# A change to a kernel

A Trainium2 kernel in Tile. Each change is traced through the code before it is run; then its result is given, and at the end why.

## The inputs

From the reference program:

~~~python
D_MODEL = 1024
BATCH = 1
SEQ = 512
DEPTH = 1
CHUNK = 64
QBLK = 128
MEM_LEN = 256
EPS = 1e-6
POOL_WIDTH = D_MODEL // 4
POOL_GROUPS = 4
POOL_GDIM = POOL_WIDTH // POOL_GROUPS
POOL_WINDOWS = (2, 4, 8, 16)
RWKV_WIDTH = D_MODEL // 4
RWKV_HEAD = 64
RWKV_HEADS = RWKV_WIDTH // RWKV_HEAD
D_DECAY_LORA = 64
D_AAA_LORA = 64
D_GATE_LORA = 128
RWKV_COLS = 3 * RWKV_WIDTH + D_DECAY_LORA + D_AAA_LORA + D_GATE_LORA
RWKV_SPLITS = tuple(int(i) for i in np.cumsum(
    [RWKV_WIDTH, RWKV_WIDTH, RWKV_WIDTH, D_DECAY_LORA, D_AAA_LORA]))
RWKV_GN_EPS = 64e-5
DIFF_WIDTH = D_MODEL // 2
DIFF_HEADS = 4
DIFF_VDIM = DIFF_WIDTH // DIFF_HEADS
DIFF_QK = DIFF_VDIM // 2
DIFF_COLS = 3 * DIFF_WIDTH
P_IN = POOL_WIDTH + RWKV_COLS + DIFF_COLS
XA_HEADS = 4
XA_HEAD = D_MODEL // XA_HEADS
D_FF = 2816
CONV_W = 3
kernel_name = "hybrid_pool_rwkv7_diffattn_streaming_encoder"
F32 = jnp.float32
~~~

The reference program's inputs, by name, type and shape:

~~~text
x: float32 [1, 512, 1024]
mem: float32 [1, 256, 1024]
mix_norm_g: float32 [1, 1024]
w_in: float32 [1, 1024, 2816]
pool_w: float32 [1, 4, 64, 64]
pool_scale: float32 [1, 256]
rwkv_mu: float32 [1, 1024]
rwkv_w0: float32 [1, 256]
rwkv_w2: float32 [1, 64, 256]
rwkv_a0: float32 [1, 256]
rwkv_a2: float32 [1, 64, 256]
rwkv_g2: float32 [1, 128, 256]
rwkv_k_k: float32 [1, 256]
rwkv_k_a: float32 [1, 256]
rwkv_r_k: float32 [1, 4, 64]
rwkv_ln_w: float32 [1, 256]
rwkv_ln_b: float32 [1, 256]
diff_q_norm: float32 [1, 2, 64]
diff_k_norm: float32 [1, 2, 64]
diff_lq1: float32 [1, 64]
diff_lk1: float32 [1, 64]
diff_lq2: float32 [1, 64]
diff_lk2: float32 [1, 64]
diff_subln: float32 [1, 128]
w_out: float32 [1, 1024, 1024]
xa_norm_g: float32 [1, 1024]
mem_norm_g: float32 [1, 1024]
xa_wq: float32 [1, 1024, 1024]
xa_wk: float32 [1, 1024, 1024]
xa_wv: float32 [1, 1024, 1024]
xa_wo: float32 [1, 1024, 1024]
xa_q_norm: float32 [1, 256]
xa_k_norm: float32 [1, 256]
ffn_norm_g: float32 [1, 1024]
ffn_w_up: float32 [1, 1024, 5632]
ffn_conv_w: float32 [1, 3, 2816]
ffn_conv_b: float32 [1, 2816]
ffn_w_down: float32 [1, 2816, 1024]
~~~

## The kernel

This version passes the check below. Parts that the changes do not touch are left out, as marked.

~~~python
import math
from contextlib import ExitStack
import numpy as np
import concourse.bass as bass
import concourse.tile as tile
from concourse import mybir
from concourse._compat import with_exitstack
F32 = mybir.dt.float32
F32R = mybir.dt.float32r
AF = mybir.ActivationFunctionType
ALU = mybir.AluOpType
AX = mybir.AxisListType
P = 128
S = 512
D = 1024
NK = D // P
M = 256
H = 4
C = 64
NC = S // C
FF = 2816
NF = FF // P
EPS = 1e-6
GN_EPS = 64e-5
CDEC = math.exp(-0.5)
LAMBDA_INIT = 0.8 - 0.6 * math.exp(0.0)
NEG = -1e30
_PCOLS = [("mix_norm_g", 8), ("xa_norm_g", 8), ("mem_norm_g", 8), ("ffn_norm_g", 8),
          ("rwkv_mu", 8), ("rwkv_w0", 2), ("rwkv_a0", 2), ("rwkv_k_k", 2), ("rwkv_k_a", 2),
          ("rwkv_r_k", 2), ("rwkv_ln_w", 2), ("rwkv_ln_b", 2), ("pool_scale", 2),
          ("diff_q_norm", 1), ("diff_k_norm", 1), ("diff_subln", 1), ("xa_q_norm", 2),
          ("xa_k_norm", 2), ("ffn_conv_w", 66), ("ffn_conv_b", 22)]
PC, _o = {}, 0
for _n, _w in _PCOLS:
    PC[_n] = _o
    _o += _w
NPC = _o
MC = {"pool_w": 0, "wa2": 256, "g2": 512, "lqk": 768}
NMC = 768 + 256
CC = {"ident": 0, "mask": 128, "bones": 256, "ones": 384, "cnt": 512, "invw": 544}
NCC = 546
# ... lines 42 to 58 left out
def _pack(inputs):
    I = {k: np.asarray(v) for k, v in inputs.items()}
    f = {k: v[0] for k, v in I.items()}
    cols = []
    for n, w in _PCOLS:
        cols.append(f[n].reshape(w, P).T)
    pvec = np.concatenate(cols, 1)
    z64 = np.zeros((64, 64), np.float32)
    pw = f["pool_w"]
    pool = [np.block([[pw[2 * i], z64], [z64, pw[2 * i + 1]]]) for i in range(2)]
    wa2 = np.concatenate([f["rwkv_w2"], f["rwkv_a2"]], 0)
    lqk = np.concatenate([f["diff_lq1"], f["diff_lk1"], f["diff_lq2"], f["diff_lk2"]])
    pmat = np.concatenate(pool + [wa2, f["rwkv_g2"], np.tile(lqk[None], (P, 1))], 1)
    def fgroup(w, c0, ko):
        g = w[:, c0:c0 + 256].reshape(-1, P, 256)[list(ko)].transpose(1, 0, 2)
        return [g[:, 0:4].reshape(P, 1024), g[:, 4:8].reshape(P, 1024)]
    def tgroup(w):
        g = w.reshape(-1, P, 512).transpose(1, 0, 2)
        return [g[:, 2 * i:2 * i + 2].reshape(P, 1024) for i in range(g.shape[1] // 2)]
    def fpair(w, c0, c1, ko):
        a, b = fgroup(w, c0, ko), fgroup(w, c1, ko)
        return [a[0], b[0], a[1], b[1]]
    std = tuple(range(8))
    u = []
    wi = f["w_in"]
    for c0 in (1024, 256, 512, 768):
        u += fgroup(wi, c0, std)
    qk = [np.concatenate([wi[:, 1280 + c:1536 + c], wi[:, 1792 + c:2048 + c]], 1) for c in (0, 256)]
    one = lambda us: [[x] for x in us]
    kv = [fgroup(f[w], c0, std) for w in ("xa_wk", "xa_wv") for c0 in range(0, 1024, 256)]
    mix = {"A": one(tgroup(qk[0])), "V": one(tgroup(wi[:, 2304:2816])), "B": one(tgroup(qk[1])),
           "z": one(fgroup(wi, 0, std)),
           "K": kv}
    for name in MIX:
        if name in mix:
            u += mix[name].pop(0)
    for w, ko in ((f["w_out"], std), (f["xa_wq"], std), (f["xa_wo"], std)):
        u += fpair(w, 0, 256, ko) + fpair(w, 512, 768, ko)
    for g in range(11):
        u += fpair(f["ffn_w_up"], g * 256, FF + g * 256, std)
    wd = f["ffn_w_down"].reshape(NF, P, D).transpose(1, 0, 2)
    for gp in range(2):
        for q in range(5):
            for g in range(2):
                c0 = gp * 512 + g * 256
                u.append(wd[:, 4 * q:4 * q + 4, c0:c0 + 256].reshape(P, 1024))
        e = wd[:, 20:22, gp * 512:gp * 512 + 512].reshape(P, 2, 2, 256).transpose(0, 2, 1, 3)
        u.append(e.reshape(P, 1024))
    wpack = np.stack(u, 0)
    cst, bias = _consts()
    return {
        "xt": np.ascontiguousarray(I["x"][0].T),
        "memt": np.ascontiguousarray(I["mem"][0].T),
        "wp": np.ascontiguousarray(wpack),
        "pvec": np.ascontiguousarray(pvec),
        "pmat": np.ascontiguousarray(pmat),
        "cst": cst,
        "bias": bias,
    }
WCFG = (3, 3, 5, 5, 2)
WENG = ((1, 3, "AG"), (8, 24, "AG"))
TB = {"xh": 8, "xl": 9, "d": 16, "r": 18, "t": 5, "b": 5, "p": 4, "kv": 9}
WARM = 8
XS, LAG = 4, 3
MIX = ("iiiAViiVAiiAiAVVtjztqsyuBsjsyjsoajcBzoamconBpucjpmmBucmuccqKsqscqcsgKskkososoKseogKkfs1Ken"
       "ossoKfsKxensofKooxfxxfk2fnefxwxfxwwwwxwww1H2QQQQRSQST1RT2STSQQQRSOTOSTORO21TOSOTSTXOOXXXXX"
       "XXN")
class _Weights:
    def __init__(self, tc, pool, wp, ahead, nraw, nhi, nlo, parts=1):
        self.tc, self.nc, self.pool, self.wp = tc, tc.nc, pool, wp
        self.ahead, self.nraw, self.nhi, self.nlo, self.parts = ahead, nraw, nhi, nlo, parts
        self.n = wp.shape[0]
        self.next = self.used = 0
        self.got = {}
    def engines(self, i):
        for a, b, e in WENG:
            if a <= i < b:
                return e
        return "AV"
    def load(self):
        nc, m = self.nc, 1024 // self.parts
        i, j = divmod(self.next, self.parts)
        with self.tc.high_priority():
            raw = self.pool.tile([P, m], F32, name=f"wr{i}_{j}", tag="wraw", bufs=self.nraw)
            hi = self.pool.tile([P, m], F32R, name=f"wh{i}_{j}", tag="whi", bufs=self.nhi)
            lo = self.pool.tile([P, m], F32R, name=f"wl{i}_{j}", tag="wlo", bufs=self.nlo)
            eh, el = self.engines(i)
            dma = nc.sync.dma_start(raw, self.wp[i, :, j * m:(j + 1) * m]).ins
            if eh == "A":
                nc.scalar.activation(hi, raw, AF.Copy)
            else:
                nc.vector.tensor_copy(hi, raw)
            (nc.vector if el == "V" else nc.gpsimd).tensor_tensor(
                lo, raw, hi.bitcast(F32), ALU.subtract)
        self.got.setdefault(i, []).append((hi, lo))
        self.next += 1
        return dma
    def ensure(self, upto):
        while self.next < (min(upto, self.n - 1) + 1) * self.parts:
            self.load()
    def get(self, width):
        i = self.used
        self.used += 1
        self.ensure(i + self.ahead)
        return [(h[:, c:c + width], l[:, c:c + width]) for h, l in self.got.pop(i)
                for c in range(0, h.shape[1], width)]
@with_exitstack
def trunk_body(ctx: ExitStack, tc: tile.TileContext, A):
    nc = tc.nc
    xt, memt, outT = A["xt"], A["memt"], A["out"]
    cp = ctx.enter_context(tc.tile_pool(name="cp", bufs=1))
    sb = ctx.enter_context(tc.tile_pool(name="sb", bufs=1))
    pp = ctx.enter_context(tc.tile_pool(name="pp", bufs=1, space=bass.MemoryType.PSUM))
    cnt = [0]
    def slot(tag, bufs, shape=(P, 512), dt=F32, nm=None):
        cnt[0] += 1
        return sb.tile(list(shape), dt, name=f"{nm or tag}_{cnt[0]}", tag=tag, bufs=bufs)
    def xh(dt=F32R, shape=(P, 512)):
        return slot("xh", TB["xh"], shape, dt)
    def xl(dt=F32R, shape=(P, 512)):
        return slot("xl", TB["xl"], shape, dt)
    def dsl(dt=F32, shape=(P, 512)):
        return slot("d", TB["d"], shape, dt)
    def rs(dt=F32, shape=(P, 512)):
        return slot("r", TB["r"], shape, dt)
    def ts(dt=F32, shape=(P, 512)):
        return slot("t", TB["t"], shape, dt)
    def bs(dt=F32, shape=(P, 1024)):
        return slot("b", TB["b"], shape, dt)
    def pslot(dt=F32R, shape=(P, 512)):
        return slot("p", TB["p"], shape, dt)
    def kvs(dt=F32, shape=(P, 512)):
        return slot("kv", TB["kv"], shape, dt)
    def small(role, shape, bufs=4):
        return slot("s_" + role, bufs, shape)
    def ps(tag, nm=None):
        cnt[0] += 1
        if tag in ("a0", "a1"):
            return pp.tile([P, 512], F32, name=f"{nm or 'ps'}_{cnt[0]}", tag=tag, bufs=1)
        return pp.tile([P, 512], F32, name=f"{nm or 'ps'}_{cnt[0]}", tag=tag, bufs=2)
    def pr(nm=None):
        return ps("pr", nm)
    def pd(nm=None):
        return ps("pd", nm)
    pre_el = []
    V, G, ACT, PE = nc.vector, nc.gpsimd, nc.scalar, nc.tensor
    mm = PE.matmul
    wz = cp.tile([P, 512], mybir.dt.bfloat16, name="wz")
    G.memset(wz, 0.0)
    pt = ps("pr", "warm")
    for _ in range(WARM):
        mm(pt, wz[:, 0:P], wz, start=True, stop=True)
    W = _Weights(tc, sb, A["wp"], *WCFG)
    pv = cp.tile([P, NPC], F32, name="pv")
    cs = cp.tile([P, NCC], F32, name="cs")
    pm = cp.tile([P, NMC], F32, name="pm")
    def pcol(n, i=0):
        return pv[:, PC[n] + i:PC[n] + i + 1]
    pre_sig = nc.scalar.preload_act_table_set("sigmoid_and_others")
    def after(ins, earlier):
        tc.add_manual_dep(ins, earlier.name, mybir.DependencyInfo(
            mybir.DependencyClass.NoSync, mybir.DependencyReason.DATA), reason="table order")
    xraw, xn, order = [], [], []
    for k in range(NK):
        with tc.high_priority():
            t = rs()
            order.append(nc.sync.dma_start(t, xt[k * P:(k + 1) * P, :]).ins)
        xraw.append(t)
        if k == 0:
            with tc.high_priority():
                order.append(nc.sync.dma_start(pv, A["pvec"]).ins)
        if k in (0, 2, 4, 6):
            order.append(W.load())
    for _ in range(2):
        order.append(W.load())
    with tc.high_priority():
        order.append(nc.sync.dma_start(cs, A["cst"]).ins)
    for _ in range(2):
        order.append(W.load())
    with tc.high_priority():
        order.append(nc.sync.dma_start(pm, A["pmat"]).ins)
    for a, b in zip(order, order[1:]):
        after(b, a)
    def cc(n, w=P):
        return cs[:, CC[n]:CC[n] + w]
    ident, ones = cc("ident"), cc("ones")
    mhalf = cp.tile([P, 32], F32, name="mhalf")
    G.memset(mhalf, -0.5)
    epst = cp.tile([P, 2], F32, name="epst")
    G.memset(epst[:, 0:1], EPS)
    G.memset(epst[:, 1:2], GN_EPS)
    def split(src, dhi, dlo, scale=None):
        if scale is None:
            ins = ACT.activation(dhi, src, AF.Copy)
            V.tensor_tensor(dlo, src, dhi.bitcast(F32), ALU.subtract)
        else:
            ins = ACT.activation(dhi, src, AF.Copy, scale=scale)
            V.scalar_tensor_tensor(dlo, src, scale, dhi.bitcast(F32), ALU.mult, ALU.subtract)
        return ins.ins
    sig_ins, el_ins = [], []
    def act_sg(*a, **k):
        sig_ins.append(ACT.activation(*a, **k).ins)
    def act_el(*a, **k):
        with tc.issue_after(pre_el[0]):
            el_ins.append(ACT.activation(*a, **k).ins)
    def mm3(out, lh, ll, rh, rl, start, stop):
        mm(out, lh, rh, start=start, stop=False)
        mm(out, lh, rl, start=False, stop=False)
        mm(out, ll, rh, start=False, stop=stop)
    def funit(pts, acts, ks, first, last):
        w = W.get(256)
        n = len(ks)
        order = ([(c, j) for c in range(2) for j in range(n)] if last
                 else [(c, j) for j in range(n) for c in range(2)])
        for c, j in order:
            ah, al = acts[ks[j]]
            sl = slice(c * P, (c + 1) * P)
            mm3(pts[c][:, 0:ah.shape[1]], w[j][0][:, sl], w[j][1][:, sl], ah, al,
                first and j == 0, last and j == n - 1)
    flip = [0]
    def fgroup(acts, evac, ks=tuple(range(8))):
        flip[0] ^= 1
        pts = [ps("a0"), ps("a1")] if flip[0] else [ps("b"), ps("b")]
        funit(pts, acts, ks[0:4], True, False)
        funit(pts, acts, ks[4:8], False, True)
        for c in range(2):
            evac(c, pts[c])
    def tgroup(acts, nt, evac):
        pts = []
        def step(u):
            if u == 0:
                pts.extend(ps(t) for t in ("a0", "a1", "b", "b"))
            w = W.get(512)
            for t in range(nt):
                for j in range(2):
                    k = 2 * u + j
                    ah, al = acts[k]
                    sl = slice(t * P, (t + 1) * P)
                    mm3(pts[t], ah[:, sl], al[:, sl], w[j][0], w[j][1], k == 0, k == 7)
            if u == 3:
                for t in range(nt):
                    evac(t, pts[t])
        return [lambda u=u: step(u) for u in range(4)]
    def sumsq(tiles, n, alloc, eng=V, behind=()):
        tot = None
        for k, t in enumerate(tiles):
            sq = alloc(F32, (P, n))
            ins = ACT.activation(sq, t, AF.Square).ins
            if behind:
                after(ins, behind[k])
            if tot is None:
                tot = sq
            else:
                eng.tensor_tensor(tot, tot, sq, ALU.add)
        return tot
    def colsum(tot, n, tag="pr"):
        pt = ps(tag, "colsum")
        for i in range(n // P):
            mm(pt[:, 2 * i:2 * i + 2], tot[:, i * P:(i + 1) * P], ones[:, 0:2],
               start=True, stop=True)
        return pt.rearrange("p (i two) -> p i two", two=2)[:, 0:n // P, 0]
    def rstd_cols(tot, n, nm, tag="pr"):
        nt = n // P
        ms = cp.tile([P, nt], F32, name=f"{nm}_ms")
        V.tensor_scalar(ms, colsum(tot, n, tag), 1.0 / D, EPS, ALU.mult, ALU.add)
        r = cp.tile([P, nt], F32, name=f"{nm}_rstd")
        G.tensor_tensor(r, ms, mhalf[:, 0:nt], ALU.pow)
        return r
    def bcast_cols(r, n, dst):
        nt = n // P
        pt = pr("bc")
        dg = kvs(F32, (P, nt, P))
        V.tensor_tensor(dg, ident.unsqueeze(1).to_broadcast([P, nt, P]),
                        r.unsqueeze(2).to_broadcast([P, nt, P]), ALU.mult)
        mm(pt[:, 0:n], ones, dg.rearrange("p t q -> p (t q)"), start=True, stop=True)
        ACT.activation(dst, pt[:, 0:n], AF.Copy)
    his = []
    for k in range(NK):
        hi, lo = xh(), xl()
        his.append(split(xraw[k], hi, lo, pcol("mix_norm_g", k)))
        xn.append((hi, lo))
    his = [his[min(k + LAG, NK - 1)] for k in range(NK)]
    xtot, xtot2 = sumsq(xraw[0:XS], S, rs, G, his[0:XS]), sumsq(xraw[XS:], S, rs, V, his[XS:])
    V.tensor_tensor(xtot, xtot, xtot2, ALU.add)
    with tc.high_priority():
        rstd_x = rstd_cols(xtot, S, "x")
        rbx = slot("rb", 1)
        bcast_cols(rstd_x, S, rbx)
    rs2 = cp.tile([P, 4], F32, name="rs2")
    V.scalar_tensor_tensor(rs2, rstd_x, 1.0 / 64, rstd_x, ALU.mult, ALU.mult)
    def shiftmix(pt, mi, dst):
        zb = kvs()
        V.tensor_tensor(zb, pt, rbx, ALU.mult)
        d = kvs()
        G.tensor_tensor(d[:, 1:S], zb[:, 0:S - 1], zb[:, 1:S], ALU.subtract)
        G.tensor_scalar(d[:, 0:1], zb[:, 0:1], -1.0, None, ALU.mult)
        V.scalar_tensor_tensor(dst, d, pcol("rwkv_mu", mi), zb, ALU.mult, ALU.add)
    def r3(a):
        return a.rearrange("p (c t) -> p c t", t=C)
    RA = [bs(F32, (P, NC, 128)) for _ in range(2)]
    VT = [rs() for _ in range(2)]
    KB = [bs(F32, (P, NC, 128)) for _ in range(2)]
    zr, zk = [None, None], [None, None]
    lora = {}
    def ev_lora(c, pt):
        t = rs()
        shiftmix(pt, 6 + c, t)
        if c == 0:
            act_sg(t[0:64], t[0:64], AF.Tanh)
            lora["wa"] = t
        else:
            sg = rs()
            act_sg(sg, t, AF.Sigmoid)
            lora["g"] = sg
    def ev_r(c, pt):
        zr[c] = rs()
        shiftmix(pt, c, zr[c])
    fgroup(xn, ev_lora)
    fgroup(xn, ev_r)
    pcum, pinv, av = [], [], []
    pend = cp.tile([P, 2, NC], F32, name="pend")
    wa2 = pm[:, MC["wa2"]:MC["wa2"] + 256]
    for p in range(2):
        cl = slice(p * P, (p + 1) * P)
        pt = pr("ua")
        mm(pt, wa2[64:128, cl], lora["wa"][64:128], start=True, stop=True)
        a = rs()
        act_sg(a, pt, AF.Sigmoid, bias=pcol("rwkv_a0", p))
        av.append(a)
    scan = kvs()
    G.memset(scan, 1.0)
    G.memset(r3(scan)[:, :, 0:1], 0.0)
    sw = []
    for p in range(2):
        cl = slice(p * P, (p + 1) * P)
        pt = pr("uw")
        mm(pt, wa2[0:64, cl], lora["wa"][0:64], start=True, stop=True)
        s = kvs()
        act_sg(s, pt, AF.Sigmoid, bias=pcol("rwkv_w0", p))
        sw.append(s)
    pre_el.append(nc.scalar.preload_act_table_set("natural_log_exp_and_others").ins)
    for i in sig_ins:
        after(pre_el[0], i)
    for p in range(2):
        cum = kvs()
        V.tensor_tensor_scan(cum, scan, sw[p], 0.0, ALU.mult, ALU.add)
        pb = rs()
        act_el(pb, cum, AF.Exp, scale=-CDEC)
        G.tensor_copy(pend[:, p], r3(pb)[:, :, C - 1])
        pi = rs()
        act_el(pi, cum, AF.Exp, scale=CDEC)
        V.tensor_tensor(RA[p][:, :, 0:64], r3(zr[p]), r3(pb), ALU.mult)
        pcum.append(pb)
        pinv.append(pi)
    def ev_k(c, pt):
        zk[c] = rs()
        shiftmix(pt, 2 + c, zk[c])
    def ev_v(c, pt):
        shiftmix(pt, 4 + c, VT[c])
    fgroup(xn, ev_k)
    fgroup(xn, ev_v)
    def tr_rows(dst, q, src):
        pt = pd("tr")
        pv4 = pt.rearrange("p (c h t) -> p c h t", c=2, h=2)
        n = dst.shape[0]
        for c in range(2):
            for p in range(2):
                PE.transpose(pv4[0:n, c, p, :], src(p, 2 * q + c), ident)
        ACT.activation(dst.rearrange("p c h t -> p (c h t)"), pt[0:n], AF.Copy)
    AV = [rs(F32, (P, 2, H, 64)) for _ in range(4)]
    def v_tr():
        for q in range(4):
            tr_rows(AV[q][64:128], q, lambda p, cg: VT[p][:, cg * C:(cg + 1) * C])
    bonus = []
    for p in range(2):
        sq = kvs()
        ACT.activation(sq, zk[p], AF.Square, scale=pcol("rwkv_k_k", p))
        pt = pr("kkn")
        mm(pt, cc("bones"), sq, start=True, stop=True)
        iv = kvs()
        V.tensor_scalar(iv, pt, 1e-24, None, ALU.max)
        act_el(iv, iv, AF.Ln)
        act_el(iv, iv, AF.Exp, scale=-0.5)
        kk = rs()
        V.scalar_tensor_tensor(kk, zk[p], pcol("rwkv_k_k", p), iv, ALU.mult, ALU.mult)
        V.scalar_tensor_tensor(RA[p][:, :, 65:128], r3(kk)[:, :, 1:C], -1.0,
                               r3(pcum[p])[:, :, 0:C - 1], ALU.mult, ALU.mult)
        G.tensor_scalar(RA[p][:, :, 64:65], r3(kk)[:, :, 0:1], -1.0, None, ALU.mult)
        V.tensor_tensor(kk, kk, av[p], ALU.mult)
        V.tensor_tensor(KB[p][:, :, 0:64], r3(kk), r3(pinv[p]), ALU.mult)
        k2 = kvs()
        V.tensor_scalar(k2, av[p], 1.0, pcol("rwkv_k_a", p), ALU.subtract, ALU.mult)
        V.scalar_tensor_tensor(k2, k2, 1.0, zk[p], ALU.add, ALU.mult)
        V.tensor_tensor(KB[p][:, :, 64:128], r3(k2), r3(pinv[p]), ALU.mult)
        rk = kvs()
        G.tensor_tensor(rk, zr[p], k2, ALU.mult)
        bo = slot("bones_rk", 2, (P, P))
        G.tensor_scalar(bo, cc("bones"), pcol("rwkv_r_k", p), None, ALU.mult)
        pt = pr("bonus")
        mm(pt, bo, rk, start=True, stop=True)
        bv = rs()
        V.tensor_tensor(bv, pt, VT[p], ALU.mult)
        bonus.append(bv)
    v_tr()
    TR, TA = ([], []), ([], [])
    BK = []
    for q in range(4):
        pts = [pr("T"), pr("T")]
# ... lines 467 to 486 left out
    RT = [rs() for _ in range(2)]
    for p in range(2):
        ACT.activation(r3(RT[p]), RA[p][:, :, 0:64], AF.Copy)
    def trv(c, h):
        return TR[h % 2][c // 4][:, c % 4, h // 2, :]
    def tav(c, h):
        return TA[h % 2][c // 4][:, c % 4, h // 2, :]
    W0 = []
    for q in range(4):
        pt = pr("W0")
# ... lines 497 to 510 left out
    def inv_start():
        NT = bs(F32, (64, 32, 32))
# ... lines 513 to 525 left out
    def inv_rows(lo, hi):
        Mi, tmp = inv["M"], inv["tmp"]
        for j in range(lo, hi):
            n = 31 - j
            a0 = Mi[:, j + 1:32, j:j + 1].to_broadcast([64, n, j])
            a1 = Mi[:, j:j + 1, 0:j].to_broadcast([64, n, j])
            o = tmp[:, 0:n, 0:j]
            V.tensor_tensor(o, a0, a1, ALU.mult)
            V.tensor_tensor(Mi[:, j + 1:32, 0:j], Mi[:, j + 1:32, 0:j], o, ALU.add)
# ... lines 535 to 540 left out
        Y.extend(bs(F32, (64, 16, 64)) for _ in range(2))
# ... lines 542 to 551 left out
        def f(t, pt):
            o = dsl()
            with tc.high_priority():
                ACT.activation(o, pt, AF.Copy)
            o3 = o.rearrange("p (g e) -> p g e", e=64)
            sq = ts()
            ACT.activation(sq, o, AF.Square)
            ms = small("ms", (P, 8))
            V.tensor_reduce(ms, sq.rearrange("p (g e) -> p g e", e=64), AX.X, ALU.add)
            V.tensor_scalar(ms, ms, rs2[:, t:t + 1], EPS, ALU.mult, ALU.add)
            r = small("r", (P, 8))
            G.tensor_tensor(r, ms, mhalf[:, 0:8], ALU.pow)
            G.tensor_scalar(r, r, rstd_x[:, t:t + 1], None, ALU.mult)
            (V if t else G).tensor_tensor(o3, o3, r.unsqueeze(2).to_broadcast([P, 8, 64]), ALU.mult)
            qkn[which, t] = o
        return f
    vd = []
    def ev_v2(t, pt):
        hi, lo = dsl(F32R), dsl(F32R)
        split(pt, hi, lo, rstd_x[:, t:t + 1])
        vd.append((hi, lo))
    bias = slot("bias", 1)
    after(nc.sync.dma_start(bias, A["bias"]).ins, order[-1])
    lam = cp.tile([P, 1], F32, name="lam")
    l2 = cp.tile([P, 2], F32, name="lam2")
# ... lines 577 to 583 left out
    gq = cp.tile([P, 8], F32, name="gq")
# ... lines 585 to 588 left out
    def qk_t(h):
        hp, hl = h // 2, h % 2
        qk = {}
        for w, gcol in ((0, gq[:, 4 + h:5 + h]), (1, pcol("diff_k_norm"))):
            pt = pd("qkT")
            for t in range(4):
                c0 = 256 * w + hl * P
                PE.transpose(pt[:, t * P:(t + 1) * P], qkn[hp, t][:, c0:c0 + P], ident)
            hi, lo = dsl(F32R), dsl(F32R)
            split(pt, hi, lo, gcol)
            qk[w] = (hi, lo)
        return qk
# ... lines 601 to 608 left out
            st = pr("S") if h == 0 else ps("b", "S")
# ... lines 610 to 631 left out
        pt, m, cols = pd("pT"), 0, []
# ... lines 633 to 644 left out
    def diff_norm(h):
        y, iv = (slot("y", 1) if h == 0 else dsl()), ts()
        ACT.activation(iv, po[h], AF.Square)
        pt = pd("ss") if h < 2 else pr("ss")
        mm(pt, ones, iv, start=True, stop=True)
        iv = ts()
        act_el(iv, pt, AF.Ln, scale=1.0 / P, bias=epst[:, 0:1])
        act_el(iv, iv, AF.Exp, scale=-0.5)
        V.scalar_tensor_tensor(y, po[h], gq[:, 1:2], iv, ALU.mult, ALU.mult)
        ydf.append(y)
    TX, U0, ATs = [], [], []
    def tx(i):
        if i == 0:
            TX.append(bs(F32, (64, 32, 32)))
        pt = pr("TX")
        p3 = pt.rearrange("p (s t) -> p s t", t=32)
        for s in range(16):
            g = 16 * i + s
            mm(p3[32:64, s, :], tav(g // 4, g % 4)[0:32, 32:64], X1[0][0:32, g, :],
               start=True, stop=True)
        ACT.activation(TX[0][32:64, 16 * i:16 * i + 16, :], p3[32:64], AF.Copy)
    def y12(i):
        pt = pr("Y12")
        p3 = pt.rearrange("p (s t) -> p s t", t=32)
        for s in range(16):
            g = 16 * i + s
            mm(p3[0:32, s, :], TX[0][32:64, g, :], Y[i][32:64, s, 32:64], start=True, stop=True)
        ACT.activation(Y[i][0:32, :, 32:64], p3[0:32], AF.Copy)
    def u0(q):
        pt = pr("U0")
        p4 = pt.rearrange("p (c h v) -> p c h v", c=2, h=4)
        for c in range(2):
            for h in range(H):
                s = (2 * q + c) * 4 + h
                mm(p4[0:64, c, h, :], Y[s // 16][:, s % 16, :], W0[q][:, c, h, :],
                   start=True, stop=True)
        if q % 2 == 0:
            U0.append(bs(F32, (64, 4, H, 64)))
        ACT.activation(U0[-1][:, (2 * q) % 4:(2 * q) % 4 + 2], p4[0:64], AF.Copy)
# ... lines 684 to 686 left out
        pt = pr("AT")
# ... lines 688 to 697 left out
    def z_pool(i):
        if i == 0:
            zpt.extend(ps("b") for _ in range(2))
            funit(zpt, xn, range(0, 4), True, False)
            return
        funit(zpt, xn, range(4, 8), False, True)
        for pt in zpt:
            u = slot("zp", 2)
            V.tensor_tensor(u, pt, rbx, ALU.mult)
            zp.append(u)
    mn, mtot = [], []
    rsm = cp.tile([P, 2], F32, name="rsm")
    rm = {}
    def mem_split(k):
        t = mraw[k]
        hi, lo = xh(F32R, (P, 2, M)), xh(F32R, (P, 2, M))
        for a in range(2):
            split(t[:, a], hi[:, a], lo[:, a], pcol("mem_norm_g", 2 * k + a))
            mn.append((hi[:, a], lo[:, a]))
# ... lines 717 to 730 left out
    def sview(c):
        return Shs[0][:, c - 1]
    yT = []
    def chunk(c):
        q, cl = c // 2, c % 2
# ... lines 736 to 738 left out
        U = AV[q][0:64, cl]
# ... lines 740 to 764 left out
        if c % 4 == 3:
# ... lines 766 to 776 left out
            for p in range(2):
                ACT.activation(r3(yT[p])[:, c - 3:c + 1, :], y4[:, :, p, :], AF.Copy)
    yrw = []
    def group_norm(p):
        pt = pr("gnm")
        mm(pt, cc("bones"), yT[p], start=True, stop=True)
        yc = rs()
        V.scalar_tensor_tensor(yc, pt, -1.0 / 64, yT[p], ALU.mult, ALU.add)
        sq = rs()
        ACT.activation(sq, yc, AF.Square)
        pt = pr("gnv")
        mm(pt, cc("bones"), sq, start=True, stop=True)
        iv = rs()
        act_el(iv, pt, AF.Ln, scale=1.0 / 64, bias=epst[:, 1:2])
        act_el(iv, iv, AF.Exp, scale=-0.5)
        V.tensor_tensor(yc, yc, iv, ALU.mult)
        ACT.activation(yc, yc, AF.Identity, scale=pcol("rwkv_ln_w", p), bias=pcol("rwkv_ln_b", p))
        G.tensor_tensor(yc, yc, bonus[p], ALU.add)
        pt = pr("gate")
        mm(pt, pm[:, MC["g2"] + p * P:MC["g2"] + (p + 1) * P], lora["g"], start=True, stop=True)
        V.tensor_tensor(yc, yc, pt, ALU.mult)
        yrw.append(yc)
    ypl = []
    def win(dst, src, d, rows=slice(0, P)):
        G.tensor_tensor(dst[rows, d:S], src[rows, d:S], src[rows, 0:S - d], ALU.add)
        G.tensor_copy(dst[rows, 0:d], src[rows, 0:d])
    def pool_half(i):
        u = zp[i]
        up = slice(64, P)
        b0, b1 = kvs(), kvs()
        if i == 0:
            win(b0, u, 1)
            win(b1, b0, 2, up)
            G.tensor_copy(b0[up], b1[up])
        else:
            win(b0, u, 1)
            win(b1, b0, 2)
# ... lines 814 to 816 left out
        t16 = small("t16", (P, 16), 2)
        G.tensor_tensor(t16, b0[:, 0:16], cs[:, CC["cnt"] + 16 * i:CC["cnt"] + 16 * i + 16],
                        ALU.mult)
        V.scalar_tensor_tensor(b1, b0, cs[:, CC["invw"] + i:CC["invw"] + i + 1], u,
                               ALU.mult, ALU.subtract)
        G.tensor_tensor(b1[:, 0:16], t16, u[:, 0:16], ALU.subtract)
        pt = pd("pool")
        mm(pt, pm[:, i * P:(i + 1) * P], b1, start=True, stop=True)
        ACT.activation(u, pt, AF.Copy, scale=pcol("pool_scale", i))
        ypl.append(u)
    def mgroup():
        pt = ps("a0")
        for u in range(2):
            w = W.get(M)
            for t in range(2):
                for j in range(4):
                    k = 4 * u + j
                    ah, al = mn[k]
                    sl = slice(t * P, (t + 1) * P)
                    mm3(pt[:, t * M:(t + 1) * M], ah[:, sl], al[:, sl], w[j][0], w[j][1],
                        k == 0 and t == 0, k == 7 and t == 1)
        return pt.rearrange("p (t m) -> p t m", t=2)
    KTr, Vr, kr = [], [], {}
    def k_rows(h):
        pt = mgroup()
        kr[h] = kvs(F32, (P, 2, M))
        ACT.activation(kr[h], pt, AF.Copy)
    def k_norm(h):
        k, kq = kr[h], kvs(F32, (P, 2, M))
        ss, r = small("kss", (P, 2)), small("kr", (P, 2))
        for t in range(2):
            ACT.activation(kq[:, t], k[:, t], AF.Square, accum_out=ss[:, t:t + 1])
        V.tensor_tensor(ss, ss, rsm, ALU.mult)
        V.tensor_scalar(ss, ss, EPS, None, ALU.add)
        G.tensor_tensor(r, ss, mhalf[:, 0:2], ALU.pow)
        V.tensor_tensor(r, r, rm[0], ALU.mult)
        for t in range(2):
            G.tensor_scalar(k[:, t], k[:, t], r[:, t:t + 1], None, ALU.mult)
    def k_t(h):
        k = kr.pop(h)
        pt = ps("a0", "kT")
        p4 = pt.rearrange("p (j m) -> p j m", j=2)
        for t in range(2):
            for j in range(2):
                PE.transpose(p4[:, j, t * P:(t + 1) * P], k[:, t, j * P:(j + 1) * P], ident)
        kt = xl(F32, (P, 2, M))
        for j in range(2):
            ACT.activation(kt[:, j], p4[:, j], AF.Copy, scale=pcol("xa_k_norm", j))
        KTr.append(kt)
    def v_rows(h):
        pt = mgroup()
        v = xl(F32, (P, 2, M))
        for t in range(2):
            ACT.activation(v[:, t], pt[:, t], AF.Copy, scale=rm[0][:, t:t + 1])
        Vr.append(v)
    steps = {
# ... lines 873 to 892 left out
    def feat(k):
        y = ypl[k] if k < 2 else yrw[k - 2] if k < 4 else ydf[k - 4]
        hi, lo = rs(F32R), rs(F32R)
        split(y, hi, lo)
        feats[k] = (hi, lo)
    def fpair_steps(acts, evac):
        pts = []
        def step(u):
            if u == 0:
                pts.extend(ps(t) for t in ("a0", "a1", "b", "b"))
            g = 2 * (u % 2)
            funit(pts[g:g + 2], acts, range(4 * (u // 2), 4 * (u // 2) + 4), u < 2, u >= 2)
            if u >= 2:
                for c in (g, g + 1):
                    evac(c, pts[c])
        return [lambda u=u: step(u) for u in range(4)]
    h1, h1n, xres = {}, {}, {}
    def x_load(k):
        xres[k] = ts()
        nc.scalar.dma_start(xres[k], xt[k * P:(k + 1) * P, :])
    def ev_h1(base):
        def f(c, pt):
            k = base + c
            t = xh(F32)
            V.tensor_tensor(t, pt, xres[k], ALU.add)
            hi, lo = dsl(F32R), dsl(F32R)
            split(t, hi, lo, pcol("xa_norm_g", k))
            h1[k] = t
            h1n[k] = (hi, lo)
        return f
    rs21 = cp.tile([P, 4], F32, name="rs21")
    gx = cp.tile([P, 2], F32, name="gx")
    G.tensor_scalar(gx, pv[:, PC["xa_q_norm"]:PC["xa_q_norm"] + 2], 1.0 / 16, None, ALU.mult)
    r1 = {}
    def h1_stats():
        r1[0] = rstd_cols(sumsq([h1[k] for k in range(8)], S, ts), S, "h1")
        V.scalar_tensor_tensor(rs21, r1[0], 1.0 / M, r1[0], ALU.mult, ALU.mult)
    on, KT, Vm, qs, qr = {}, {}, {}, {}, {}
    def k_split(h):
        kt = bs(F32R, (P, 2, 2, M))
        split(KTr[h], kt[:, 0], kt[:, 1])
        KT[h] = (kt[:, 0], kt[:, 1])
    def v_split(h):
        hi, lo = rs(F32R, (P, 2, M)), rs(F32R, (P, 2, M))
        split(Vr[h], hi, lo)
        Vm[h] = (hi, lo)
    def ev_q(base):
        def f(c, pt):
            hi, lo = rs(F32R), rs(F32R)
            split(pt, hi, lo, gx[:, c % 2:c % 2 + 1])
            sq = ts()
            ACT.activation(sq, pt, AF.Square)
            qs[base + c] = (hi, lo, sq)
        return f
    def q_stats(h):
        s0, s1 = qs[2 * h][2], qs[2 * h + 1][2]
        V.tensor_tensor(s0, s0, s1, ALU.add)
        ms = small("qms", (P, 4))
        V.tensor_tensor(ms, colsum(s0, S), rs21, ALU.mult)
        V.tensor_scalar(ms, ms, EPS, None, ALU.add)
        r = small("qr", (P, 4))
        G.tensor_tensor(r, ms, mhalf[:, 0:4], ALU.pow)
        G.tensor_tensor(r, r, r1[0], ALU.mult)
        qr[h] = r
    ptx, ex = {}, {}
    def cross_s(h, tp):
        r, qq, (kh, kl) = qr[h], (qs[2 * h], qs[2 * h + 1]), KT[h]
        pt = pr("Sx")
        p3 = pt.rearrange("p (t m) -> p t m", t=2)
        for t in range(2):
            sl = slice((2 * tp + t) * P, (2 * tp + t + 1) * P)
            for j in range(2):
                mm3(p3[:, t, :], qq[j][0][:, sl], qq[j][1][:, sl], kh[:, j], kl[:, j],
                    j == 0, j == 1)
        mx, Z, rz = small("nmx", (P, 2)), small("Z", (P, 2)), small("rz", (P, 2))
        V.tensor_reduce(mx, p3, AX.X, ALU.max)
        V.scalar_tensor_tensor(mx, mx, -1.0, r[:, 2 * tp:2 * tp + 2], ALU.mult, ALU.mult)
        e = ts(F32, (P, 2, M))
        for t in range(2):
            act_el(e[:, t], p3[:, t, :], AF.Exp, scale=r[:, 2 * tp + t:2 * tp + t + 1],
                   bias=mx[:, t:t + 1], accum_out=Z[:, t:t + 1])
        V.reciprocal(rz, Z)
        for t in range(2):
            V.tensor_scalar(e[:, t], e[:, t], rz[:, t:t + 1], None, ALU.mult)
        ex[h, tp] = e
    def cross_t(h, tp):
        if tp == 0:
            pa = pslot if h % 2 == 0 else kvs
            ptx[h] = [pa(F32R), pa(F32R)], [pa(F32R), pa(F32R)]
        e = ex.pop((h, tp))
        pt = pd("pTx")
        p4 = pt.rearrange("p (b t q) -> p b t q", b=2, t=2)
        for t in range(2):
            for b in range(2):
                PE.transpose(p4[:, b, t, :], e[:, t, b * P:(b + 1) * P], ident)
        ob = pt.rearrange("p (b q) -> p b q", b=2)
        sl = slice(2 * tp * P, (2 * tp + 2) * P)
        for b in range(2):
            split(ob[:, b], ptx[h][0][b][:, sl], ptx[h][1][b][:, sl])
    def cross_o(h, j):
        pt = pd("ox")
        for b in range(2):
            vh, vl = Vm[h]
            sl = slice(j * P, (j + 1) * P)
            mm3(pt, vh[:, b, sl], vl[:, b, sl], ptx[h][0][b], ptx[h][1][b], b == 0, b == 1)
        hi, lo = (xl(), xl()) if h < 2 else (dsl(F32R), dsl(F32R))
        split(pt, hi, lo)
        on[2 * h + j] = (hi, lo)
    h2, h2n = {}, {}
    def ev_h2(base):
        def f(c, pt):
            k = base + c
            t = dsl()
            V.tensor_tensor(t, pt, h1[k], ALU.add)
            hi, lo = rs(F32R), rs(F32R)
            split(t, hi, lo, pcol("ffn_norm_g", k))
            h2[k] = t
            h2n[k] = (hi, lo)
        return f
    rb2 = slot("rb", 1)
    def h2_stats():
        bcast_cols(rstd_cols(sumsq([h2[k] for k in range(8)], S, ts), S, "h2"), S, rb2)
    steps.update({
        "w": fpair_steps(feats, ev_h1(0)) + fpair_steps(feats, ev_h1(4)),
        "x": [lambda k=k: x_load(k) for k in range(8)],
        "H": [h1_stats],
        "1": [lambda h=h: k_split(h) for h in range(H)],
        "2": [lambda h=h: v_split(h) for h in range(H)],
        "Q": fpair_steps(h1n, ev_q(0)) + fpair_steps(h1n, ev_q(4)),
        "R": [lambda h=h: q_stats(h) for h in range(H)],
        "S": [lambda h=h, i=i: cross_s(h, i) for h in range(H) for i in range(2)],
        "T": [lambda h=h, i=i: cross_t(h, i) for h in range(H) for i in range(2)],
        "O": [lambda h=h, j=j: cross_o(h, j) for h in range(H) for j in range(2)],
        "X": fpair_steps(on, ev_h2(0)) + fpair_steps(on, ev_h2(4)),
        "N": [h2_stats],
    })
    for name in MIX:
        steps[name].pop(0)()
    assert not any(steps.values())
    pre_ge = nc.scalar.preload_act_table_set("gelu_and_others").ins
    for i in el_ins[-16:]:
        after(pre_ge, i)
    def mtile(i):
        if i < 5:
            t = bs(F32R, (P, 2, 512))
        else:
            f = kvs if i < 9 else pslot if i < 10 else xh if i < 14 else xl if i < 18 else rs if i < 20 else dsl
            return f(F32R), f(F32R)
        return t[:, 0], t[:, 1]
    mt = {}
    def up_group(g):
        pa, pb = [ps("a0"), ps("a1")], [ps("b"), ps("b")]
        funit(pa, h2n, range(0, 4), True, False)
        funit(pb, h2n, range(0, 4), True, False)
        funit(pa, h2n, range(4, 8), False, True)
        funit(pb, h2n, range(4, 8), False, True)
        cw = lambda tap, i: pv[:, PC["ffn_conv_w"] + 22 * tap + i:PC["ffn_conv_w"] + 22 * tap + i + 1]
        for c in range(2):
            i = 2 * g + c
            a = ts()
            V.tensor_tensor(a, pa[c], rb2, ALU.mult)
            ca = ts()
            ACT.activation(ca, a, AF.Identity, scale=cw(2, i), bias=pcol("ffn_conv_b", i))
            V.scalar_tensor_tensor(ca[:, 1:S], a[:, 0:S - 1], cw(1, i), ca[:, 1:S], ALU.mult, ALU.add)
            V.scalar_tensor_tensor(ca[:, 2:S], a[:, 0:S - 2], cw(0, i), ca[:, 2:S], ALU.mult, ALU.add)
            ACT.activation(ca, ca, AF.Gelu)
            b = ts()
            V.tensor_tensor(b, pb[c], rb2, ALU.mult)
            V.tensor_tensor(b, b, ca, ALU.mult)
            hi, lo = mtile(i)
            split(b, hi, lo)
            mt[i] = (hi, lo)
    for g in range(11):
        up_group(g)
    for gp in range(2):
        pts = [ps(t) for t in (("a0", "a1", "b", "b"), ("pr", "pr", "pd", "pd"))[gp]]
        for q in range(5):
            for g in range(2):
                funit(pts[2 * g:2 * g + 2], mt, range(4 * q, 4 * q + 4), q == 0, False)
        w = W.get(256)
        for g in range(2):
            for c in range(2):
                sl = slice(c * P, (c + 1) * P)
                for j in range(2):
                    mm3(pts[2 * g + c], w[2 * g + j][0][:, sl], w[2 * g + j][1][:, sl], mt[20 + j][0], mt[20 + j][1],
                        False, j == 1)
                k = 4 * gp + 2 * g + c
                o = ts()
                V.tensor_tensor(o, pts[2 * g + c], h2[k], ALU.add)
                nc.sync.dma_start(outT[k * P:(k + 1) * P, :], o)
def kernel(**inputs):
    import concourse.bacc as bacc
    from concourse.bass_utils import run_bass_kernel_spmd
    arrays = _pack(inputs)
    nc = bacc.Bacc("TRN2", target_bir_lowering=False, num_devices=1)
    A, feed = {}, {}
    for n, a in arrays.items():
        feed[f"in_{n}_dram"] = a
        A[n] = nc.dram_tensor(f"in_{n}_dram", a.shape, F32, kind="ExternalInput").ap()
    A["out"] = nc.dram_tensor("out_0_dram", (D, S), F32, kind="ExternalOutput").ap()
    with tile.TileContext(nc, schedule_with_timeline_sim=True) as tc:
        trunk_body(tc, A)
    r = run_bass_kernel_spmd(nc, [feed], core_ids=[0])
    return np.ascontiguousarray(r.results[0]["out_0_dram"].T)[None]
~~~

## The check

Each version is built for the chip and then run in the instruction-level simulator with its race detector on. The run must end, and the outputs must be finite and agree with the reference within bounds. A version can fail by a data race, a semaphore race, a deadlock, NaN or inf, wrong values, a read of memory that it has not written, or a refusal by the build. The simulator fills memory that was never written with NaN and refuses most reads of bytes that still belong to an earlier tile. Tile gives a tile its slot at its first write; tiles of one tag take their slots in the order in which the code first writes them, while other ready work may be reordered; a deadlock over slots is found when the kernel is built.

## Change 1, to the kernel above

~~~diff
--- before.py
+++ after.py
@@ -117,6 +117,7 @@
     }
 WCFG = (3, 3, 5, 5, 2)
 WENG = ((1, 3, "AG"), (8, 24, "AG"))
+WFIRST = 66
 TB = {"xh": 8, "xl": 9, "d": 16, "r": 18, "t": 5, "b": 5, "p": 4, "kv": 9}
 WARM = 8
 XS, LAG = 4, 3
@@ -127,7 +128,7 @@
     def __init__(self, tc, pool, wp, ahead, nraw, nhi, nlo, parts=1):
         self.tc, self.nc, self.pool, self.wp = tc, tc.nc, pool, wp
         self.ahead, self.nraw, self.nhi, self.nlo, self.parts = ahead, nraw, nhi, nlo, parts
-        self.n = wp.shape[0]
+        self.n = WFIRST
         self.next = self.used = 0
         self.got = {}
     def engines(self, i):
@@ -167,12 +168,15 @@
     nc = tc.nc
     xt, memt, outT = A["xt"], A["memt"], A["out"]
     cp = ctx.enter_context(tc.tile_pool(name="cp", bufs=1))
-    sb = ctx.enter_context(tc.tile_pool(name="sb", bufs=1))
+    keep = ctx.enter_context(tc.tile_pool(name="keep", bufs=1))
+    sbx = ExitStack()
+    sb = sbx.enter_context(tc.tile_pool(name="sb", bufs=1))
     pp = ctx.enter_context(tc.tile_pool(name="pp", bufs=1, space=bass.MemoryType.PSUM))
     cnt = [0]
     def slot(tag, bufs, shape=(P, 512), dt=F32, nm=None):
         cnt[0] += 1
-        return sb.tile(list(shape), dt, name=f"{nm or tag}_{cnt[0]}", tag=tag, bufs=bufs)
+        pool = keep if tag in ("d", "t") else sb
+        return pool.tile(list(shape), dt, name=f"{nm or tag}_{cnt[0]}", tag=tag, bufs=bufs)
     def xh(dt=F32R, shape=(P, 512)):
         return slot("xh", TB["xh"], shape, dt)
     def xl(dt=F32R, shape=(P, 512)):
@@ -203,7 +207,7 @@
     pre_el = []
     V, G, ACT, PE = nc.vector, nc.gpsimd, nc.scalar, nc.tensor
     mm = PE.matmul
-    wz = cp.tile([P, 512], mybir.dt.bfloat16, name="wz")
+    wz = sb.tile([P, 512], mybir.dt.bfloat16, name="wz")
     G.memset(wz, 0.0)
     pt = ps("pr", "warm")
     for _ in range(WARM):
@@ -1032,49 +1036,175 @@
     pre_ge = nc.scalar.preload_act_table_set("gelu_and_others").ins
     for i in el_ins[-16:]:
         after(pre_ge, i)
-    def mtile(i):
-        if i < 5:
-            t = bs(F32R, (P, 2, 512))
+    mt = {}
+    def cw(tap, i):
+        return pv[:, PC["ffn_conv_w"] + 22 * tap + i:PC["ffn_conv_w"] + 22 * tap + i + 1]
+    def conv(i, a, ca):
+        ACT.activation(ca, a, AF.Identity, scale=cw(2, i), bias=pcol("ffn_conv_b", i))
+        V.scalar_tensor_tensor(ca[:, 1:S], a[:, 0:S - 1], cw(1, i), ca[:, 1:S], ALU.mult, ALU.add)
+        V.scalar_tensor_tensor(ca[:, 2:S], a[:, 0:S - 2], cw(0, i), ca[:, 2:S], ALU.mult, ALU.add)
+    pa, pb = [ps("a0"), ps("a1")], [ps("b"), ps("b")]
+    funit(pa, h2n, range(0, 4), True, False)
+    funit(pb, h2n, range(0, 4), True, False)
+    funit(pa, h2n, range(4, 8), False, True)
+    funit(pb, h2n, range(4, 8), False, True)
+    for c in range(2):
+        a, ca, b = ts(), ts(), ts()
+        V.tensor_tensor(a, pa[c], rb2, ALU.mult)
+        V.tensor_tensor(b, pb[c], rb2, ALU.mult)
+        conv(c, a, ca)
+        ACT.activation(ca, ca, AF.Gelu)
+        mt[c] = dsl()
+        V.tensor_tensor(mt[c], b, ca, ALU.mult)
+    sbx.close()
+    s2 = ctx.enter_context(tc.tile_pool(name="s2", bufs=1, reuse_waits="tile"))
+    def t2(tag, bufs, shape=(P, 4, 256), dt=F32):
+        cnt[0] += 1
+        return s2.tile(list(shape), dt, name=f"{tag}_{cnt[0]}", tag=tag, bufs=bufs)
+    hn = [t2("hn", 2, (P, 4, 512)) for i in range(2)]
+    for k in range(8):
+        V.scalar_tensor_tensor(hn[k // 4][:, k % 4], h2[k], pcol("ffn_norm_g", k), rb2, ALU.mult, ALU.mult)
+    def quarter(i, j):
+        return hn[j][:, :, i * 256:(i + 1) * 256]
+    SX = {}
+    def sx(j, src):
+        hi, lo = t2("sx", 14, dt=F32R), t2("sx", 14, dt=F32R)
+        split(src, hi, lo)
+        SX[j] = (hi, lo)
+    def diff(x, y):
+        d = t2("ca", 3)
+        G.tensor_tensor(d, x, y, ALU.subtract)
+        return d
+    sx(0, quarter(0, 0))
+    s1 = diff(quarter(1, 0), quarter(1, 1))
+    sx(1, s1)
+    sg = diff(quarter(0, 0), s1)
+    sx(2, sg)
+    sx(3, quarter(0, 1))
+    sx(4, diff(quarter(1, 0), quarter(0, 0)))
+    sx(5, quarter(1, 1))
+    sx(6, diff(quarter(0, 1), sg))
+    wp = A["wp"]
+    raw, tsum, WX = {}, {}, {}
+    prep = [0]
+    def wload(u):
+        raw[u] = t2("wraw", 4)
+        nc.sync.dma_start(raw[u].rearrange("p k m -> p (k m)"), wp[u])
+        return raw[u]
+    def wsplit(n, src):
+        hi, lo = t2("whi", 4, dt=F32R), t2("wlo", 4, dt=F32R)
+        split(src, hi, lo)
+        WX[n] = (hi, lo)
+    def wadd(x, y):
+        t = t2("wt", 3)
+        G.tensor_tensor(t, x, y, ALU.add)
+        return t
+    NS = 10
+    def wprep(n):
+        if n >= 7 * NS:
+            u = WFIRST + 4 * NS + n - 7 * NS
+            if u < wp.shape[0]:
+                wsplit(n, wload(u))
+            return
+        g, j = divmod(n, 7)
+        u = WFIRST + 4 * g
+        if j == 0:
+            wsplit(n, wload(u))
+        elif j == 1:
+            tsum[1] = wadd(raw[u], wload(u + 1))
+            wsplit(n, tsum[1])
+        elif j == 2:
+            tsum[2] = wadd(tsum[1], wload(u + 3))
+            wsplit(n, tsum[2])
+        elif j == 3:
+            wsplit(n, wload(u + 2))
+        elif j == 4:
+            wsplit(n, wadd(raw[u + 1], raw[u + 3]))
+        elif j == 5:
+            wsplit(n, wadd(tsum[2], raw[u + 2]))
         else:
-            f = kvs if i < 9 else pslot if i < 10 else xh if i < 14 else xl if i < 18 else rs if i < 20 else dsl
-            return f(F32R), f(F32R)
-        return t[:, 0], t[:, 1]
-    mt = {}
-    def up_group(g):
-        pa, pb = [ps("a0"), ps("a1")], [ps("b"), ps("b")]
-        funit(pa, h2n, range(0, 4), True, False)
-        funit(pb, h2n, range(0, 4), True, False)
-        funit(pa, h2n, range(4, 8), False, True)
-        funit(pb, h2n, range(4, 8), False, True)
-        cw = lambda tap, i: pv[:, PC["ffn_conv_w"] + 22 * tap + i:PC["ffn_conv_w"] + 22 * tap + i + 1]
+            wsplit(n, raw[u + 3])
+    def wget(n):
+        with tc.high_priority():
+            while prep[0] <= n + 3:
+                wprep(prep[0])
+                prep[0] += 1
+        return WX.pop(n)
+    def product(n, pt, first, last):
+        wh, wl = wget(n)
+        sh, sl = SX[n % 7]
         for c in range(2):
-            i = 2 * g + c
-            a = ts()
-            V.tensor_tensor(a, pa[c], rb2, ALU.mult)
-            ca = ts()
-            ACT.activation(ca, a, AF.Identity, scale=cw(2, i), bias=pcol("ffn_conv_b", i))
-            V.scalar_tensor_tensor(ca[:, 1:S], a[:, 0:S - 1], cw(1, i), ca[:, 1:S], ALU.mult, ALU.add)
-            V.scalar_tensor_tensor(ca[:, 2:S], a[:, 0:S - 2], cw(0, i), ca[:, 2:S], ALU.mult, ALU.add)
-            ACT.activation(ca, ca, AF.Gelu)
-            b = ts()
-            V.tensor_tensor(b, pb[c], rb2, ALU.mult)
-            V.tensor_tensor(b, b, ca, ALU.mult)
-            hi, lo = mtile(i)
-            split(b, hi, lo)
-            mt[i] = (hi, lo)
-    for g in range(11):
-        up_group(g)
+            for k in range(4):
+                cl = slice(c * P, (c + 1) * P)
+                mm3(pt[:, c * 256:(c + 1) * 256], wh[:, k, cl], wl[:, k, cl], sh[:, k], sl[:, k],
+                    first and c == 0 and k == 0, last and c == 1 and k == 3)
+    def halves(pt):
+        return pt.rearrange("p (c t) -> p c t", c=2)
+    t0, t1 = slice(0, 256), slice(256, 512)
+    for g in range(NS):
+        n = 7 * g
+        a, b, ca = (t2(x, 1, (P, 2, 512)) for x in ("ga", "gb", "gc"))
+        x, y = ps("b"), ps("pr")
+        product(n, x, True, True)
+        p1 = ts(F32, (P, 2, 256))
+        ACT.activation(p1, halves(x), AF.Copy)
+        product(n + 1, y, True, True)
+        z = ps("a0")
+        product(n + 2, z, True, True)
+        v2 = ts(F32, (P, 2, 256))
+        V.tensor_tensor(v2, halves(z), p1, ALU.subtract)
+        product(n + 3, x, False, True)
+        ACT.activation(a[:, :, t0], halves(x), AF.Copy)
+        z = ps("a1")
+        product(n + 4, z, True, True)
+        v3 = ts(F32, (P, 2, 256))
+        V.tensor_tensor(v3, halves(z), v2, ALU.add)
+        V.tensor_tensor(b[:, :, t1], halves(y), v3, ALU.add)
+        z = ps("pd")
+        product(n + 5, z, True, True)
+        V.tensor_tensor(a[:, :, t1], halves(z), v3, ALU.subtract)
+        product(n + 6, y, False, True)
+        V.tensor_tensor(b[:, :, t0], halves(y), v2, ALU.add)
+        for c in range(2):
+            conv(2 * g + 2 + c, a[:, c], ca[:, c])
+        ACT.activation(ca, ca, AF.Gelu)
+        for c in range(2):
+            i = 2 * g + 2 + c
+            mt[i] = dsl() if i < 8 else t2("mt", 14, (P, 512))
+            V.tensor_tensor(mt[i], b[:, c], ca[:, c], ALU.mult)
+    mx = {}
+    for i in range(22):
+        if 14 <= i < 18:
+            if i % 2 == 0:
+                hx = t2("hn", 2, (P, 4, 512), F32R)
+            t = hx[:, 2 * (i % 2):2 * (i % 2) + 2]
+        elif i < 14:
+            t = t2("sx", 14, (P, 2, 512), F32R)
+        else:
+            t = t2(("ga", "gb", "gc", "ca")[i - 18], (1, 1, 1, 3)[i - 18], (P, 2, 512), F32R)
+        split(mt[i], t[:, 0], t[:, 1])
+        mx[i] = (t[:, 0], t[:, 1])
+    nd = [7 * NS]
+    def dunit():
+        nd[0] += 1
+        h, l = wget(nd[0] - 1)
+        return [(h[:, j], l[:, j]) for j in range(4)]
     for gp in range(2):
         pts = [ps(t) for t in (("a0", "a1", "b", "b"), ("pr", "pr", "pd", "pd"))[gp]]
         for q in range(5):
             for g in range(2):
-                funit(pts[2 * g:2 * g + 2], mt, range(4 * q, 4 * q + 4), q == 0, False)
-        w = W.get(256)
+                w = dunit()
+                for j in range(4):
+                    for c in range(2):
+                        sl = slice(c * P, (c + 1) * P)
+                        mm3(pts[2 * g + c], w[j][0][:, sl], w[j][1][:, sl], *mx[4 * q + j],
+                            q == 0 and j == 0, False)
+        w = dunit()
         for g in range(2):
             for c in range(2):
                 sl = slice(c * P, (c + 1) * P)
                 for j in range(2):
-                    mm3(pts[2 * g + c], w[2 * g + j][0][:, sl], w[2 * g + j][1][:, sl], mt[20 + j][0], mt[20 + j][1],
+                    mm3(pts[2 * g + c], w[2 * g + j][0][:, sl], w[2 * g + j][1][:, sl], *mx[20 + j],
                         False, j == 1)
                 k = 4 * gp + 2 * g + c
                 o = ts()
@@ -1084,7 +1214,7 @@
     import concourse.bacc as bacc
     from concourse.bass_utils import run_bass_kernel_spmd
     arrays = _pack(inputs)
-    nc = bacc.Bacc("TRN2", target_bir_lowering=False, num_devices=1)
+    nc = bacc.Bacc("TRN2", target_bir_lowering=False, num_devices=1, dynamic_dma_scratch_size=512)
     A, feed = {}, {}
     for n, a in arrays.items():
         feed[f"in_{n}_dram"] = a
~~~

### Trace

1. The diff, in order.
 - `WFIRST = 66`; `_Weights.n` becomes 66 instead of `wp.shape[0]`.
 - A pool `keep` takes tags `d` and `t`. The other slots stay in `sb`, which now sits on its own stack `sbx`.
 - `wz` moves from `cp` to `sb`.
 - FFN group 0 runs as before, but its products go to `mt[0]`, `mt[1]` in `dsl()`. Then `sbx.close()` runs and `s2` opens with tags hn, sx, ca, wraw, whi, wlo, wt, ga, gb, gc, mt.
 - Groups 1 to 10 use seven products of half size over `SX[0..6]` and combined weights.
 - `mx` re-splits `mt` into slots of hn, sx, ga, gb, gc, ca; the down projection reads `mx`.
 - `dynamic_dma_scratch_size=512` is added to `Bacc`.

2. Unit indices. The packed units are 8 of the input groups, then A 4, V 4, B 4 and z 2 as `MIX` interleaves them, and K 16, which is 38. Three square matrices of 8 units give 62. FFN group 0 takes 62 to 65, so the four `funit` calls use the last units below 66. Groups 1 to 10 take 66 to 105, and the down units start at 106 = `WFIRST + 4 * NS`. There are 2 * (10 + 1) = 22 of them, ending at 127. `wprep` at n = 92 gives u = 128 and is stopped by `u < wp.shape[0]`. Indices agree.

3. Do the seven products give both outputs? Let A0, B0, A1, B1 be units u to u+3, and Xtk token half t, K half k.
 - M0 = A0·X00. M1 = (A0+B0)(X10−X11). M2 = (A0+B0+B1)(X00−X10+X11). M3 = A1·X01. M4 = (B0+B1)(X10−X00). M5 = (A0+A1+B0+B1)·X11. M6 = B1(X01−X00+X10−X11).
 - `a[t0]` = M0+M3 = A0·X00+A1·X01, as needed.
 - v2 = M2−M0. v3 = v2+M4 = A0(X11−X10)+(B0+B1)X11.
 - `b[t1]` = M1+v3 = B0·X10+B1·X11. `a[t1]` = M5−v3 = A0·X10+A1·X11. `b[t0]` = M1+M6+v2 = B0·X00+B1·X01.
 The algebra holds, signs included.

4. PSUM flags. `product(n, x, True, True)` starts only at c = 0, k = 0. The PSUM page of the Trainium skill says this clears the whole bank's bits, so columns 256 to 511 are overwritten by c = 1's first matmul and then added to. `product(n + 3, x, False, True)` comes after a read and after a stop; the same page says `last_mm` has no effect and that a synchronised read in mid-group is allowed. The bits are still set, so M3 adds. `y` follows the same path with M6. Bank tags: a0 1, a1 1, b 2, pr 2, pd 2, which is 8 banks. No conflict here.

5. Ring orders. Raw loads run u, u+1, u+3, u+2; the next group's load reuses the slot of `raw[u]`, last read at j = 1. In `wt` the fourth tile of a group waits for `tsum[1]`, read already at j = 2. `whi`/`wlo` have 4 slots with preparation through n + 3: for n = 0 the four are 0, 1, 2, 3; n = 1 prepares 4, whose slot product 0 has already been traced to read. Tag `d`: eight `h2` plus `mt[0..7]` is 16 of 16, with earlier users done. Tag `t`: p1, v2, v3 fit in 5. No cycle.

6. Operands. `G.tensor_tensor` in `diff` and `wadd` has SBUF operands only. Reads of `halves(...)` are on VectorE and ScalarE, each VectorE instruction with a single PSUM input. Legal.

7. A moved lifetime: `rb2 = slot("rb", 1)` belongs to `sb`, and `hn` is computed from `rb2` after `sbx.close()`. Who protects those bytes? `h2` is tag `d` and safe in `keep`; `rb2` is not kept. Whether a read after the close still counts among the accessors that delay reuse depends on builder behaviour not printed. This stays a possible fault (an access to a released tile, or a race with a later `s2` write).

8. Space, since pools changed size. First the constant check on the passing code: `WCFG` has parts = 2, so W tiles are 512 columns, 2 KiB. W is 3+5+5 = 13 tiles, 26 KiB. xh 16, xl 18, d 32, r 36, t 10, b 20, p 8, kv 18 KiB make 158. With rb, y, bias, zp and bones_rk at about 11, and cp near 9, the total is about 204 KiB plus small tiles, consistent with the SBUF page's 208 usable of 224 KiB. So the way of counting is sound.

9. Now the second phase, in bytes per partition. `t2` defaults to (P, 4, 256) F32, 4096 B.
 - hn 2 × 8192 = 16384
 - sx 14 × 4096 = 57344
 - ca 3 × 4096 = 12288
 - wraw 4 × 4096 = 16384
 - whi 16384, wlo 16384
 - wt 3 × 4096 = 12288
 - ga, gb, gc 3 × 4096 = 12288
 - mt 14 × 2048 = 28672
 Sum for s2: 188416 B, 184 KiB.
 - keep: d 16 × 2048 = 32768, t 5 × 2048 = 10240, together 43008 B.
 s2 + keep = 231424 B. The physical partition is 224 KiB = 229376 B, so these two already exceed it by 2048 B.
 - cp adds `cs` 2184, `pm` 4096, `pv` 604 and small tiles, at least 6884 B more, giving 238308 B or more.

10. Does anything reduce that? The smaller DMA scratch recovers at most the 16 KiB carveout, and the comparison used the full 224 KiB already. `sb` is wholly gone by then and counted as zero. Slots of one tag are shared, but the eleven tags are distinct, and the `mx` tiles reuse hn, sx, ga, gb, gc, ca with equal byte sizes: (P, 2, 512) is 4096 B. `keep` and `cp` stay open, since `ts()`, `dsl()` and `pcol` are still used after `s2` opens. `mt` has 14 slots, and in code order i = 8 to 21 are all live until `mx`. The excess stands.

11. Weighing. The algebra, unit indices, PSUM flags and rings close. The `rb2` read after the close is possible trouble, dependent on unseen builder rules. The space shortage holds on every schedule and is met while building, before anything runs. The forecast is a build refusal for lack of SBUF space.

Verdict before the run: the build refuses it (chance of passing: 5 in 100).

### Result

The version was refused by the build.

~~~text
ValueError: Not enough space for pool "s2" with 184 kb per partition, max_allocated=0 in MemoryType.SB. There was 173.90625 kb per partition left
  Pool allocated at kernel.py:1060
  line 1224, in kernel: trunk_body(tc, A)
~~~

## Trying a fix

Steps 9 and 10 found this fault: pool "s2" asks 184 KiB where 173.90625 is left, so 10.09375 KiB must go. The patch also keeps `rb2` from step 7, at 2 KiB, so the streamed weight tags, the only shallow-able buffers, give up 16.

~~~diff
--- before.py
+++ after.py
@@ -176,5 +176,5 @@
     def slot(tag, bufs, shape=(P, 512), dt=F32, nm=None):
         cnt[0] += 1
-        pool = keep if tag in ("d", "t") else sb
+        pool = keep if tag in ("d", "t", "rb") else sb
         return pool.tile(list(shape), dt, name=f"{nm or tag}_{cnt[0]}", tag=tag, bufs=bufs)
     def xh(dt=F32R, shape=(P, 512)):
@@ -1089,13 +1089,13 @@
     prep = [0]
     def wload(u):
-        raw[u] = t2("wraw", 4)
+        raw[u] = t2("wraw", 3)
         nc.sync.dma_start(raw[u].rearrange("p k m -> p (k m)"), wp[u])
         return raw[u]
     def wsplit(n, src):
-        hi, lo = t2("whi", 4, dt=F32R), t2("wlo", 4, dt=F32R)
+        hi, lo = t2("whi", 3, dt=F32R), t2("wlo", 3, dt=F32R)
         split(src, hi, lo)
         WX[n] = (hi, lo)
     def wadd(x, y):
-        t = t2("wt", 3)
+        t = t2("wt", 2)
         G.tensor_tensor(t, x, y, ALU.add)
         return t
@@ -1127,5 +1127,5 @@
     def wget(n):
         with tc.high_priority():
-            while prep[0] <= n + 3:
+            while prep[0] <= n + 2:
                 wprep(prep[0])
                 prep[0] += 1
~~~

s2 falls to 168 KiB against 171.90625 left once `keep` grows to 44. Preparation through n + 2 matches three `whi`/`wlo` slots; `raw[u]` is read before `u + 2` loads; the fourth `wt` sum can take the j = 4 sum's slot after its split. Hidden risks are a slot cycle in `wt`, the close of `sb` before `pp`, and accuracy of the combined products. They leave a moderate doubt. Chance of passing: 77 in 100.

The patched version stopped with an error in the simulator.

~~~text
RuntimeError: I-5243: start=False matmul into ps_820_5124 outside an open accumulation group in that PSUM bank (none started, already stopped, or the data belongs to another group): missing start=True?
~~~

### A second try, on top of the first

The first fault is gone: the build accepts the pools and the run reaches a second fault that it hid. The message refuses a `start=False` matmul outside an open group. In each group `product(n, x, True, True)` opens the bank and closes it at c = 1, k = 3; then `product(n + 3, x, False, True)` adds to it with no start. `y` has the same slip between `product(n + 1, y, True, True)` and `product(n + 6, y, False, True)`. Step 4 passed this on hardware's `last_mm` rule; the simulator keeps stricter books. Column half c = 1 also begins without a start, but inside an open group, as `mgroup` does. The repair here gives M3 and M6 their own groups. Leaving the first groups open instead would make `p1` and `b[:, :, t1]` read unfinished sums, which no printed line shows the simulator accepting.

~~~diff
--- before.py
+++ after.py
@@ -1154,6 +1154,7 @@
         v2 = ts(F32, (P, 2, 256))
         V.tensor_tensor(v2, halves(z), p1, ALU.subtract)
-        product(n + 3, x, False, True)
-        ACT.activation(a[:, :, t0], halves(x), AF.Copy)
+        z = ps("b")
+        product(n + 3, z, True, True)
+        V.tensor_tensor(a[:, :, t0], halves(z), p1, ALU.add)
         z = ps("a1")
         product(n + 4, z, True, True)
@@ -1164,6 +1165,8 @@
         product(n + 5, z, True, True)
         V.tensor_tensor(a[:, :, t1], halves(z), v3, ALU.subtract)
-        product(n + 6, y, False, True)
         V.tensor_tensor(b[:, :, t0], halves(y), v2, ALU.add)
+        z = ps("pr")
+        product(n + 6, z, True, True)
+        V.tensor_tensor(b[:, :, t0], b[:, :, t0], halves(z), ALU.add)
         for c in range(2):
             conv(2 * g + 2 + c, a[:, c], ca[:, c])
~~~

Every product now opens and closes its own group, and every read follows a stop. Tags `b` and `pr` have two banks each, so M3 and M6 fit beside `x` and `y`. `p1` already holds M0, and each VectorE add has one PSUM input. SBUF totals do not change; `p1` lives longer among five `t` slots, with only `v2` and `v3` beside it in the group. What remains is the unmeasured accuracy and any fault behind this one. Chance of passing: 83 in 100.

The patched version passed the check.

The run confirms that the `s2` pool fits, the group refusal is gone and the outputs agree; the patched version was not run on a chip. The patch cures both faults for the check. It gives up one product of preparation, the in-bank sums of M3 and M6, and the second free `b` and `pr` bank. Not "the only shallow-able buffers": `ca` had three slots too. Keeping `rb` was not tested alone.

## Why change 1 failed

The rule behind the first message is that a pool's whole footprint must fit the space left beside the pools still open; the SBUF page gives the partition's size. Before the change `sb` was never closed and served the FFN with its own tags.

The second rule is the simulator's: a `start=False` matmul issued as in `mm3` needs a group still open in its bank, and `stop=True` ends it. On the chip, by the PSUM page, `last_mm` has no observable effect and the bits stay set, so M3 and M6 would have added as intended. Before the change the printed matmul groups were evacuated only after their stop and never added to again.

On a chip. The build refuses this version, so no program exists and nothing reaches a chip.

The trace in hindsight. Steps 9 and 10 decided the first refusal, and they hold. Step 7 left open whether `rb2` may be read after `sbx.close()`. No run settles it: the refusal came before anything ran, and the patched version keeps `rb` in `keep`, so it does not have that doubt.

Step 4 accepted `product(n + 3, x, False, True)` on the PSUM page's rules, which describe the chip. It did not ask whether the simulator counts a stopped group as closed. The first try's run showed that it does, so step 11's statement that the PSUM flags close does not hold for this check.

To carry over. When a change opens an SBUF pool, add up bufs times tile bytes for every tag of the new pool, and compare with the partition less the DMA scratch and the pools that stay open. Then, for the simulator, check that every `start=False` matmul issued as in `mm3` falls between a start and the stop of its own group.
